# A change to a kernel

A Trainium2 kernel in Tile. Each change is traced through the code before it is run; then its result is given, and at the end why.

## The inputs

From the reference program:

~~~python
D_MODEL = 1024
BATCH = 1
SEQ = 256
DEPTH = 1
HEAD_DIM = 64
BLK = 128
NEG_INF = -1e30
SWA_WINDOW = 128
A_Q_HEADS = 4
A_KV_HEADS = 2
A_GROUP = A_Q_HEADS // A_KV_HEADS
A_COLS = (A_Q_HEADS + 2 * A_KV_HEADS) * HEAD_DIM
DILATED_PAIRS = ((128, 1), (512, 4), (2048, 16))
B_N_GROUPS = len(DILATED_PAIRS)
B_HEADS_PER_GROUP = 4
B_HEADS = B_N_GROUPS * B_HEADS_PER_GROUP
B_COLS = 3 * B_HEADS * HEAD_DIM
SEQ_ALIGN = BLK * max(d for _, d in DILATED_PAIRS)
C_HEADS = 8
C_NOPE = 64
C_ROPE = 32
C_V = 64
Q_LORA = 256
KV_LORA = 128
ROPE_THETA = 10000.0
C_COLS = Q_LORA + KV_LORA + C_ROPE
N_IN = A_COLS + B_COLS + C_COLS
D_MIX = A_Q_HEADS * HEAD_DIM + B_HEADS_PER_GROUP * HEAD_DIM + C_HEADS * C_V
N_BUCKETS = 32
MAX_DISTANCE = 2048
N_BIAS_HEADS = A_Q_HEADS + B_HEADS
N_GROUPS = 4
EXPERTS_PER_GROUP = 8
N_EXPERTS = N_GROUPS * EXPERTS_PER_GROUP
TOP_K = 2
D_EXPERT = 256
ROW_BLK = 256
DEEPNORM_ALPHA = (2 * DEPTH) ** 0.25
DEEPNORM_BETA = (8 * DEPTH) ** -0.25
def setup_inputs(seed=0):
    out = dict(first_inputs(seed))
    for name, value in second_inputs(seed + 1).items():
        if name != "x":
            out[name + "_2"] = value
    return out
def setup_inputs(seed=0):
    import zlib
    import numpy as np
    out = dict(_drawn_inputs(seed))
    spreads = {}
    factors = {'sinks': 7.357,
     'rel_bias': 2.99,
     'mla_q_norm': 4.641,
     'b_route_group': 4.45,
     'gqa_q_norm_2': 8.0,
     'gqa_k_norm_2': 8.0,
     'mem_norm_2': 8.0,
     'diff_lambda_2': 2.882,
     'diff_subln_2': 8.0,
     'b_route_expert': 2.982}
    for name, (base, spread) in spreads.items():
        noise = np.random.default_rng([zlib.crc32(name.encode()), seed]).standard_normal(out[name].shape)
        drawn = base * np.exp(spread * noise) if base else spread * noise
        out[name] = __import__('jax').numpy.asarray(drawn.astype(out[name].dtype))
    for name, factor in factors.items():
        out[name] = (out[name] * factor).astype(out[name].dtype)
    return out
~~~

## The kernel

This version passes the check below. Parts that the changes do not touch are left out, as marked.

~~~python
import math
from contextlib import ExitStack
import numpy as np
import concourse.bass as bass
import concourse.tile as tile
from concourse import mybir
from concourse._compat import with_exitstack
F32 = mybir.dt.float32
F32R = mybir.dt.float32r
I32 = mybir.dt.int32
AF = mybir.ActivationFunctionType
OP = mybir.AluOpType
AX = mybir.AxisListType
PSUM = bass.MemoryType.PSUM
DRAM = bass.MemoryType.DRAM
NEG = -1e30
# ... lines 17 to 28 stand in the diff
    nc.scalar.preload_act_table_set("natural_log_exp_and_others")
    cp = ctx.enter_context(tc.tile_pool(name="cp", bufs=1))
# ... lines 31 to 34 left out
    def dump(name, ap):
        if dbg is not None and name in dbg:
            nc.gpsimd.dma_start(dbg[name], ap)
    def ps(tag, cols=512):
        t = pp.tile([128, 512], F32, tag=tag, name="ps_" + tag, bufs=2)
        return t[:, :cols]
    def g8(dt=F32, shape=(128, 8, 256)):
        return gp.tile(list(shape), dt, tag="g8", name="g8", bufs=4)
    def g4(dt=F32, shape=(128, 4, 256)):
        return gp.tile(list(shape), dt, tag="g4", name="g4", bufs=6)
    stream = []
    for i in range(13):
# ... lines 47 to 59 stand in the diff
    rings = {"a": ring_a}
# ... lines 61 to 71 stand in the diff
            if len(src.shape) == 2 and src.shape[0] == 2:
                for i in range(2):
                    nc.sync.dma_start(t[:, i * 1024:(i + 1) * 1024], src[i:i + 1, :].to_broadcast([128, 1024]))
            else:
                nc.sync.dma_start(t[:, :src.shape[1]], src)
            held.append((t, r))
            st["next"] += 1
    def take():
        t, r = held[st["take"]]
        st["take"] += 1
        free.append(r)
        return t
    xres = cp.tile([128, 2, 1024], F32)
    cst = cp.tile([128, C_END], F32)
    vec = cp.tile([128, V_END], F32)
    dl = cp.tile([128, 2, 4, 32], F32)
    lam = cp.tile([128, 2], F32)
    ones = cp.tile([128, 128], F32)
    eps5 = 1e-5
    eps6 = 1e-6
    ident = cst[:, C_ID:C_ID + 128]
# ... lines 93 to 95 left out
    tri = cst[:, C_TRI:C_TRI + 128]
    bones = cst[:, C_BO:C_BO + 128]
# ... lines 98 to 103 stand in the diff
        return vec[:, i:i + n]
    def rstd_wide(pool, src, scale, eps, n, bufs=2):
        v = pool.tile([128, n], F32, tag="rv", name="rv", bufs=bufs)
        r = pool.tile([128, n], F32, tag="rr", name="rr", bufs=bufs)
        q = pool.tile([128, n], F32, tag="rq", name="rq", bufs=bufs)
        nc.vector.tensor_scalar(v, src, scale, eps, op0=OP.mult, op1=OP.add)
        nc.scalar.activation(r, v, AF.Ln)
        nc.scalar.activation(r, r, AF.Exp, scale=-0.5)
        nc.scalar.activation(q, r, AF.Square)
        nc.vector.scalar_tensor_tensor(q, q, -0.5, v, op0=OP.mult, op1=OP.mult)
        nc.vector.scalar_tensor_tensor(r, q, 1.5, r, op0=OP.add, op1=OP.mult)
        return r
    def rstd_small(pool, src, scale, eps, n):
        v = pool.tile([128, n], F32, tag="sv", name="sv", bufs=4)
        r = pool.tile([128, n], F32, tag="sr", name="sr", bufs=4)
        nc.gpsimd.tensor_scalar(v, src, scale, eps, op0=OP.mult, op1=OP.add)
        nc.gpsimd.tensor_tensor(r, v, mhalf[:, :n], op=OP.pow)
        return r
    def split(hi, lo, src, eng=None):
        nc.scalar.activation(hi, src, AF.Copy)
        (eng or nc.vector).tensor_tensor(lo, src, hi.bitcast(F32), op=OP.subtract)
    def mm3(o, lh, ll, rh, rl, first, last, shared=False):
        nc.tensor.matmul(o, lh, rh, start=first, stop=False, skip_group_check=shared)
        nc.tensor.matmul(o, lh, rl, start=False, stop=False, skip_group_check=shared)
# ... lines 128 to 133 stand in the diff
        return hi, lo
    def project(xh, xl, kind, eng=None):
        t = take()
        p = ps("acc")
        pv = [p[:, 0:256], p[:, 256:512]]
        for u in range(2):
            hi, lo = split_unit(t[:, u * 1024:(u + 1) * 1024], 4, eng)
# ... lines 141 to 151 left out
    def to_features(dst_cb, src):
        for kk in range(4):
            pt = ps("t")
            for j in range(2):
                k = 2 * kk + j
                for b in range(2):
                    nc.tensor.transpose(pt[:, j * 256 + b * 128:j * 256 + b * 128 + 128],
                                        src[:, b, k * 128:(k + 1) * 128], ident)
            dst_cb(kk, pt.rearrange("p (j t) -> p j t", j=2))
    def rope(pool, dst, p, cos, sin, scale=1.0):
        t1 = pool.tile([128, 256], F32, tag="rp1", name="rp1", bufs=2)
        t2 = pool.tile([128, 256], F32, tag="rp2", name="rp2", bufs=2)
        nc.vector.scalar_tensor_tensor(t1, p, scale, cos, op0=OP.mult, op1=OP.mult)
        nc.vector.stream_shuffle(t2, p, SWAP16)
        nc.vector.scalar_tensor_tensor(t2, t2, scale, sin, op0=OP.mult, op1=OP.mult)
        dst(t1, t2)
    def spread(dst, i):
        for c in range(2):
            p = ps("o")
            for k in range(4):
                nc.tensor.matmul(p[:, k * 128:k * 128 + 128], col(i + 4 * c + k).to_broadcast([128, 128]), ident,
                                 start=True, stop=True)
            nc.scalar.activation(dst[:, c * 512:c * 512 + 512], p, AF.Copy)
    def pool_scale(x, s):
# ... lines 176 to 183 stand in the diff
        nc.sync.dma_start(cst, a["cst"])
        oth = otl = None
# ... lines 186 to 188 left out
        nc.sync.dma_start(relb, a["rel"])
        nc.sync.dma_start(tb[0:32, 0:384], a["oneh"])
# ... lines 191 to 202 stand in the diff
            nc.vector.tensor_tensor(tb[0:16, 768:1152], pb, tb[0:16, 384:768], op=OP.add)
            bd = dr.tile([16, 384], F32)
            nc.scalar.dma_start(bd, tb[0:16, 768:1152])
            bias = w.tile([128, 16, 256], F32, name="bias")
            bsrc = bd[:]
            for j in range(4):
                nc.scalar.dma_start(bias[32 * j:32 * j + 32],
# ... lines 210 to 215 left out
        def attend(heads, dst):
# ... lines 217 to 221 left out
            for groups, sink in heads:
# ... lines 223 to 225 left out
                nm = w.tile([128, 2], F32, tag="nm", name="nm", bufs=4)
# ... lines 227 to 238 left out
            for i, (groups, sink) in enumerate(heads):
                sb, nm = sbs[i], nms[i]
# ... lines 241 to 252 left out
            for g in range(n):
                pTs = []
                for i, sb in enumerate(sbs):
                    pt = ps("t", 384)
# ... lines 257 to 275 left out
        sq = g4(shape=(128, 3, 256))
# ... lines 277 to 285 left out
        m1 = ps("o", 256)
        nc.tensor.matmul(m1, ones, sq[:, 0, :], start=True, stop=False)
        nc.tensor.matmul(m1, ones, sq[:, 1, :], start=False, stop=True)
        m2 = ps("o", 256)
# ... lines 290 to 293 left out
        rk = rstd_wide(w, m2, 1.0 / 128, eps6, 256, 1)
# ... lines 295 to 300 left out
        qa = w.tile([128, 2, 256], F32)
# ... lines 302 to 310 left out
        pt = ps("t", 256)
# ... lines 312 to 314 left out
        bias = make_bias()
# ... lines 316 to 321 left out
        for u in range(2):
            n = 4 if u == 0 else 2
            hi, lo = split_unit(uq[:, u * 1024:u * 1024 + n * 256], n)
            for i in range(n):
# ... lines 326 to 332 left out
                else:
                    def put(t1, t2, i=i):
                        for h in range(4):
                            r = slice(32 * h, 32 * h + 32)
                            nc.vector.tensor_tensor(q96[64:96, 4 * i + h, :], t1[r], t2[r], op=OP.add)
                    rope(w, put, p, cosl, sinl, sc)
        hi, lo = split_unit(ukv[:, :1024])
# ... lines 340 to 347 left out
        nc.scalar.activation(k96[64:96, :, :], kr[64:96].rearrange("p (o t) -> p o t", o=1).to_broadcast([32, 8, 256]),
                             AF.Copy)
        for b in range(2):
            p = ps("acc", 512)
            tk = slice(b * 128, b * 128 + 128)
            mm3(p, ch[:, 2, tk], cl[:, 2, tk], fh[:, 512:], fl[:, 512:], True, True)
# ... lines 354 to 365 stand in the diff
            kb = w.tile([128, 3, 256], F32, tag="kb", name="kb", bufs=2)
            vb = w.tile([128, 2, 256], F32, tag="vb", name="vb", bufs=2)
            p = project(xh, xl, "f")
            nc.scalar.activation(qb[:, 0, :], p[0], AF.Copy, scale=0.125)
            nc.vector.tensor_scalar(qb[:, 1, :], p[1], 0.125, None, op0=OP.mult)
            latent(2 * hp)
            p = project(xh, xl, "f")
# ... lines 373 to 381 left out
            if hp == 0:
                v3 = w.tile([128, 2, 256], F32)
                p = project(xh, xl, "t")
                nc.scalar.activation(v3[:, 0, :], p[0], AF.Copy)
                nc.vector.tensor_copy(v3[:, 1, :], p[1])
            pair = []
            for j in range(2):
                h = 2 * hp + j
                r = slice(64 * j, 64 * j + 64)
# ... lines 391 to 397 stand in the diff
    mv = kp.tile([128, 2, 2, 256], F32)
    e2 = ctx.enter_context(ExitStack())
    w = e2.enter_context(tc.tile_pool(name="b2", bufs=1))
# ... lines 401 to 418 stand in the diff
        if l == 1:
            free.append(keep)
        t = take()
        for i in range(2):
            p = ps("acc", 256)
            for k in range(8):
                nc.tensor.matmul(p, t[:, k * 256 + i * 128:k * 256 + i * 128 + 128], mn[:, k, :],
                                 start=k == 0, stop=k == 7)
            nc.scalar.activation(mkT[:, l, i, :], p, AF.Copy)
        feed()
        t = take()
        for i in range(2):
            p = ps("acc", 256)
            for k in range(8):
                nc.tensor.matmul(p, mn[:, k, i * 128:i * 128 + 128], t[:, k * 256:k * 256 + 256],
                                 start=k == 0, stop=k == 7)
            nc.scalar.activation(mv[:, l, i, :], p, AF.Copy)
        feed()
    st6 = w.tile([128, 2, 4, 6], F32)
    for c in range(4):
        p = project(oth, otl, "t")
        cs = slice(c * 256, c * 256 + 256)
# ... lines 441 to 470 stand in the diff
        def sm(n, name, **kw):
            return w.tile([128, 2, n], F32, tag=name, name=name, **kw)
        def bc(t, n):
            return t.to_broadcast([128, 2, n])
        def io(n):
            return iota[:, :n].rearrange("p (o n) -> p o n", o=1).to_broadcast([128, 2, n])
        def first_max(src, n, tag):
            mx = sm(1, tag + "mx")
            nc.vector.tensor_reduce(mx, src, axis=AX.X, op=OP.max)
            c = sm(n, tag + "c")
            nc.vector.tensor_tensor(c, src, bc(mx, n), op=OP.is_lt)
            nc.vector.scalar_tensor_tensor(c, c, 64.0, io(n), op0=OP.mult, op1=OP.add)
            ix = sm(1, tag + "ix")
            nc.vector.tensor_reduce(ix, c, axis=AX.X, op=OP.min)
            oh = sm(n, tag + "oh")
            nc.vector.tensor_tensor(oh, io(n), bc(ix, n), op=OP.is_equal)
# ... lines 487 to 537 stand in the diff
        nc.vector.tensor_tensor(e2_, m2, m1, op=OP.subtract)
        nc.scalar.activation(e2_, e2_, AF.Exp)
        w1 = sm(1, "w1")
        w2 = sm(1, "w2")
        nc.vector.tensor_scalar(w1, e2_, 1.0, None, op0=OP.add)
        nc.vector.reciprocal(w1, w1)
        nc.vector.tensor_tensor(w2, e2_, w1, op=OP.mult)
# ... lines 545 to 551 stand in the diff
            for i in range(2):
                nc.gpsimd.tensor_tensor(dp[:, l, i, :], dl[:, l, 2 * i, :], dl[:, l, 2 * i + 1, :], op=OP.mult)
        nc.vector.tensor_reduce(ds_, dp.rearrange("p a b c -> p (a b) c"), axis=AX.X, op=OP.add)
        nc.scalar.activation(ds_, ds_, AF.Exp)
        for l in range(2):
# ... lines 557 to 604 stand in the diff
            for half in range(2):
# ... lines 606 to 614 stand in the diff
            h = w.tile([128, 256], F32, tag="h", name="h", bufs=2)
            nc.scalar.activation(sg, gu[:, 0:256], AF.Exp, scale=-1.0)
            nc.vector.tensor_scalar(sg, sg, 1.0, None, op0=OP.add)
# ... lines 618 to 620 left out
            pt = ps("t", 256)
            for i in range(2):
                nc.tensor.transpose(pt[:, i * 128:i * 128 + 128], h[:, i * 128:i * 128 + 128], ident)
# ... lines 624 to 630 stand in the diff
                    for j in range(4):
                        nc.tensor.matmul(dn[32 * j:32 * j + 32], ht[:, i, 32 * j:32 * j + 32],
                                         ws[j][:, i * 1024 + c * 512:i * 1024 + c * 512 + 512],
# ... lines 634 to 665 stand in the diff
                                nc.vector.tensor_scalar(t32[:, b, :], iota, ctr, None, op0=OP.is_equal)
# ... lines 667 to 676 stand in the diff
                                        c0 = k * 256 + f * 128
                                        nc.tensor.matmul(p, wt[:, c0:c0 + 128], x1t[:, k, :], start=k == 0, stop=k == 7)
                                    if part == 0:
                                        nc.scalar.activation(hs[:, f, :], p, AF.Exp, scale=-1.0)
                                        nc.vector.tensor_scalar(hs[:, f, :], hs[:, f, :], 1.0, None, op0=OP.add)
# ... lines 682 to 688 stand in the diff
                                    for f in range(2):
                                        nc.tensor.matmul(p, hs[:, f, b * 128:b * 128 + 128],
                                                         wt[:, f * 1024 + c * 512:f * 1024 + c * 512 + 512],
                                                         start=f == 0, stop=f == 1)
# ... lines 693 to 698 stand in the diff
        st2 = w.tile([128, 2, 2, 6], F32)
# ... lines 700 to 702 left out
        layer_norm(nc, w, acc, xres, st2, ln2, eps5, rstd_small)
    dump("x2", xres)
# ... lines 705 to 709 left out
    for l in range(2):
        li = 0.8 - 0.6 * math.exp(-0.3 * l)
        xh, xl = g8(F32R), g8(F32R)
        xn = w.tile([128, 2, 1024], F32, tag="on", name="xn")
# ... lines 714 to 728 left out
        on = w.tile([128, 8, 256], F32, tag="on", name="on")
# ... lines 730 to 740 left out
        def soft(q, k):
# ... lines 742 to 745 left out
            nm = w.tile([128, 2], F32, tag="nm", name="nm", bufs=8)
# ... lines 747 to 753 left out
        def pv(es, vs):
            pTs = []
            for i, e in enumerate(es):
                pt = ps("t", 512)
# ... lines 758 to 773 left out
        def diff_pair(i):
# ... lines 775 to 786 left out
            sq = w.tile([128, 256], F32, tag="sq", name="sq", bufs=2)
# ... lines 788 to 801 left out
            sq = w.tile([128, 256], F32, tag="sq", name="sq", bufs=2)
# ... lines 803 to 856 left out
        y = w.tile([128, 2, 1024], F32, tag="on", name="y")
# ... lines 858 to 862 left out
                j = w.tile([128, 256], F32, tag="sq", name="sq", bufs=2)
# ... lines 864 to 867 left out
        nc.vector.tensor_reduce(ss, s4, axis=AX.X, op=OP.add)
# ... lines 869 to 874 left out
def layer_norm(nc, w, x, dst, st6, gb, eps, rstd_small):
    for b in range(2):
        mvt = w.tile([128, 2], F32, tag="lnm", name="lnm", bufs=2)
        nc.vector.bn_aggr(mvt, st6[:, b].rearrange("p a b -> p (a b)"))
        r = rstd_small(w, mvt[:, 1:2], 1.0, eps, 1)
        nc.vector.scalar_tensor_tensor(x[:, b, :], x[:, b, :], mvt[:, 0:1], gb[:, 0:1024], op0=OP.subtract, op1=OP.mult)
        nc.vector.scalar_tensor_tensor(dst[:, b, :], x[:, b, :], r, gb[:, 1024:2048], op0=OP.mult, op1=OP.add)
# ... lines 882 to 885 left out
def _constants():
# ... lines 887 to 895 left out
    cl, sl = tables(t)
# ... lines 897 to 913 left out
def _pack(i):
    A = {k: np.asarray(v) for k, v in i.items()}
# ... lines 916 to 926 left out
    qa = np.concatenate([h * 64 + r(64) for h in (0, 2, 1, 3)])
    cols = [C + r(256), np.concatenate([C + 256 + r(128)] + [C + 384 + r(32)] * 4), qa, 256 + r(256)]
    hpc = []
    for hp in range(2):
# ... lines 931 to 934 left out
    for hp, (q, k, v) in enumerate(hpc):
        cols += [np.concatenate(z) for z in ((q[0], q[1]), (q[2], k[0]), (k[1], k[2]), (v[0], v[1]))]
        if hp == 0:
            cols.append(np.concatenate([hpc[0][2][2], hpc[1][2][2]]))
    o["w1"] = slots(A["w_in"][0], cols)
    uq = A["w_uq"][0].reshape(2, 128, 8, 96)
    tiles = [uq[:, :, 2 * j:2 * j + 2, :64] for j in range(4)] + [uq[:, :, 4 * j:4 * j + 4, 64:] for j in range(2)]
# ... lines 942 to 948 stand in the diff
    wg = A["w_expert_gate"][0].reshape(8, 4, 8, 128, 256).transpose(0, 1, 3, 2, 4).reshape(8, 4, 128, 2048)
    wu = A["w_expert_up"][0].reshape(8, 4, 8, 128, 256).transpose(0, 1, 3, 2, 4).reshape(8, 4, 128, 2048)
    wd = A["w_expert_down"][0].reshape(8, 4, 2, 128, 1024).transpose(0, 1, 3, 2, 4).reshape(8, 4, 128, 2048)
    o["we"] = np.concatenate([wg, wu, wd], 1)
    o["memt"] = kmaj(A["mem_2"][0].T).reshape(128, 2048)
    o["wkv"] = np.stack([slots(A["w_mem_kv_2"][l], [r(256), 256 + r(256)]) for l in range(2)])
    offs = np.cumsum([0, 384, 384, 384, 384, 384, 128, 128, 384, 256, 256])
    dq, dk, dv, dg, gq, gk, gv, gg, mq, mg = [z + r(n) for z, n in zip(offs, (384, 384, 384, 384, 384, 128, 128, 384, 256, 256))]
    pair = np.concatenate([np.concatenate([j * 64 + r(64), (3 + j) * 64 + r(64)]) for j in range(3)])
# ... lines 958 to 965 left out
    rows = np.concatenate([r(384), 384 + pair, r(768, 1024)])
    o["wo2"] = np.stack([slots(A["w_out_2"][l][rows], [c * 256 + r(256) for c in range(4)]) for l in range(2)])
    o["ln"] = np.concatenate([A["ln1_g"], A["ln1_b"], A["ln2_g"], A["ln2_b"], A["post_norm_2"]])
    o["dl"] = A["diff_lambda_2"].reshape(1, 256)
    v = np.zeros((128, V_END), f)
    v[:, V_PRE:V_PRE + 16] = A["pre_norm_2"].reshape(16, 128).T
    v[:, V_MEM:V_MEM + 16] = A["mem_norm_2"].reshape(16, 128).T
    v[:, V_QN:V_QN + 2] = A["mla_q_norm"].reshape(2, 128).T
# ... lines 974 to 981 stand in the diff
    o["cst"], o["oneh"], o["bmask"] = _constants()
# ... lines 983 to 996 left out
~~~

## The check

Each version is built for the chip and then run in the instruction-level simulator with its race detector on. The run must end, and the outputs must be finite and agree with the reference within bounds. A version can fail by a data race, a semaphore race, a deadlock, NaN or inf, wrong values, a read of memory that it has not written, or a refusal by the build. The simulator fills memory that was never written with NaN and refuses most reads of bytes that still belong to an earlier tile. Tile gives a tile its slot at its first write; tiles of one tag take their slots in the order in which the code first writes them, while other ready work may be reordered; a deadlock over slots is found when the kernel is built. The race detector takes semaphore waits and drains, with what follows from them, as order. Queue order serves between TensorE's matmuls and transposes, except in the row-tile case below; on another engine it does not order a compute instruction's write after an earlier compute instruction's read, whatever the distance. It also counts as data races, when nothing orders them, two engines on one PSUM bank and 32-partition quadrant, reads included; two matmuls from different row tiles of one tiling mode into one bank and quadrant; and two Pool instructions in which different Q7 cores both read or both write the same 16 partitions, the cores being counted from each operand's start partition. A wait on an engine's compute instruction covers its earlier compute instructions. Most reads of SBUF or PSUM bytes last written under another tensor's name are refused, padding included.

## Change 1, to the kernel above

~~~diff
--- before.py
+++ after.py
@@ -17,12 +17,15 @@
 ALPHA = 2.0 ** 0.25
 CAP = 32
 RING_A = 6
-RING_B = 6
+RING_B = 7
+RING_G = 2
+MEM_AT = (2, 4)
+DENSE_AT = 5
 SWAP16 = [(i + 16) % 32 for i in range(32)]
 C_ID, C_CL, C_SL, C_CA, C_SA, C_CM, C_TRI, C_BO, C_IO = 0, 128, 384, 640, 896, 1152, 1408, 1536, 1664
 C_END = 1696
-V_PRE, V_MEM, V_QN, V_KVN, V_SUB, V_GQ, V_GK, V_BR, V_SINK, V_LN2 = 0, 16, 32, 34, 35, 37, 39, 41, 42, 46
-V_END = 62
+V_PRE, V_MEM, V_QN, V_KVN, V_SUB, V_GQ, V_GK, V_SINK, V_LN1, V_LN2 = 0, 16, 32, 34, 35, 37, 39, 41, 45, 61
+V_END = 77
 @with_exitstack
 def kernel_body(ctx: ExitStack, tc: tile.TileContext, a: dict, out: bass.AP, dbg=None):
     nc = tc.nc
@@ -47,13 +50,15 @@
         stream.append(a["w1"][i])
         if i == 3:
             stream += [a["wuq"], a["wukv"]]
-    stream.append(a["memt"])
     stream += [a["wo1"][i] for i in range(4)]
     stream.append(a["ln"][0:2])
+    last_g = len(stream) + 24
     for g in range(8):
-        if g < 2:
-            stream += [a["wkv"][g, s] for s in range(2)]
         stream += [a["we"][g, s] for s in range(12)]
+        if g == MEM_AT[0]:
+            stream.append(a["memt"])
+        if g in MEM_AT:
+            stream += [a["wkv"][MEM_AT.index(g), s] for s in range(2)]
     last_moe = len(stream)
     for l in range(2):
         stream += [a["w2"][l, s] for s in range(12)] + [a["wo2"][l, s] for s in range(4)]
@@ -61,11 +66,13 @@
     held, free = [], ["a"] * RING_A
     st = {"next": 0, "take": 0, "lo": 0}
     def new_slot(r):
+        if r == "g":
+            return g8(shape=(128, 2048))
         return rings[r].tile([128, 2048], F32, tag="ring_" + r, name="ring_" + r)
     def feed():
         while free and st["next"] < len(stream):
             r = free.pop(0)
-            if r == "b" and st["next"] >= last_moe:
+            if (r == "b" and st["next"] >= last_moe) or (r == "g" and st["next"] >= last_g):
                 continue
             src = stream[st["next"]]
             t = new_slot(r)
@@ -98,6 +105,7 @@
     iota = cst[:, C_IO:C_IO + 32]
     mhalf = cp.tile([128, 2], F32)
     wr = cp.tile([128, 8, 36], F32)
+    br = cp.tile([128, 36], F32)
     nc.vector.memset(mhalf, -0.5)
     nc.vector.memset(ones, 1.0)
     def col(i, n=1):
@@ -128,6 +136,11 @@
         nc.tensor.matmul(o, ll, rh, start=False, stop=last, skip_group_check=shared)
     def split_unit(src, n=4, eng=None):
         hi, lo = g4(F32R), g4(F32R)
+        if st["take"] == 1:
+            v = src.rearrange("p (k c) -> p k c", k=n)
+            for k in range(0, n, 2):
+                split(hi[:, k:k + 2, :], lo[:, k:k + 2, :], v[:, k:k + 2, :])
+            return hi, lo
         st["lo"] += 1
         eng = eng or (nc.gpsimd if st["lo"] % 3 == 0 else nc.vector)
         split(hi[:, :n, :], lo[:, :n, :], src.rearrange("p (k c) -> p k c", k=n), eng)
@@ -176,8 +189,12 @@
         nc.gpsimd.tensor_scalar(x, x, s, 1.0, op0=OP.mult, op1=OP.mult)
     with ExitStack() as e1:
         xt = g8()
+        w0 = new_slot(free.pop(0))
+        held.append((w0, "a"))
+        st["next"] = 1
         for u in range(2):
             nc.sync.dma_start(xt[:, 4 * u:4 * u + 4, :], a["xt"][:, 4 * u:4 * u + 4, :])
+            nc.sync.dma_start(w0[:, 1024 * u:1024 * u + 1024], stream[0][:, 1024 * u:1024 * u + 1024])
         hold, free[:] = free[1:], free[:1]
         feed()
         nc.sync.dma_start(vec, a["vec"])
@@ -191,12 +208,9 @@
         nc.sync.dma_start(tb[0:16, 384:768], a["bmask"])
         free[:] = hold
         feed()
-        nc.scalar.dma_start(dl.rearrange("p a b c -> p (a b c)"), a["dl"].to_broadcast([128, 256]))
-        nc.scalar.dma_start(xres, a["x"])
-        nc.scalar.dma_start(wr, a["wr"])
         xh, xl = g8(F32R), g8(F32R)
-        for u in range(2):
-            split(xh[:, 4 * u:4 * u + 4, :], xl[:, 4 * u:4 * u + 4, :], xt[:, 4 * u:4 * u + 4, :])
+        for u in range(4):
+            split(xh[:, 2 * u:2 * u + 2, :], xl[:, 2 * u:2 * u + 2, :], xt[:, 2 * u:2 * u + 2, :])
         def make_bias():
             pb = ps("s", 384)[:16]
             nc.tensor.matmul(pb, relb, tb[0:32, 0:384], start=True, stop=True)
@@ -354,12 +368,16 @@
             nc.vector.tensor_copy(vc[:, b, :], p)
         feed()
         oth, otl = g8(F32R), g8(F32R)
+        nc.sync.dma_start(xres, a["x"])
+        nc.sync.dma_start(dl.rearrange("p a b c -> p (a b c)"), a["dl"].to_broadcast([128, 256]))
+        nc.sync.dma_start(wr, a["wr"])
+        nc.sync.dma_start(br, a["br"].to_broadcast([128, 36]))
         for i in range(2):
             attend([([(qa[64 * j:64 * j + 64, i, :], ka[64 * j:64 * j + 64], bias[:, i + 2 * j, :],
                        va[:, :, 64 * j:64 * j + 64])], col(V_SINK + i + 2 * j)) for j in range(2)], i)
         def latent(i):
             attend([([(q96[:, h, :], k96[:, h, :], causal, vc[:, :, h * 64:h * 64 + 64])], None)
-                    for h in (2 * i, 2 * i + 1)], 4 + i)
+                    for h in (2 * i, 2 * i + 1)], 2 + i)
         v3 = None
         for hp in range(2):
             qb = w.tile([128, 3, 256], F32, tag="qb", name="qb", bufs=2)
@@ -391,7 +409,7 @@
                 vs = [vb[:, :, g * 128 + 64 * j:g * 128 + 64 * j + 64] for g in range(2)]
                 vs.append(v3[:, :, h * 64:h * 64 + 64])
                 pair.append(([(qb[r, g, :], kb[r, g, :], bias[:, 4 + 4 * g + h, :], vs[g]) for g in range(3)], None))
-            attend(pair, 2 + hp)
+            attend(pair, 6 + hp)
         dump("oth", oth.bitcast(F32))
     kp = ctx.enter_context(tc.tile_pool(name="kp", bufs=1))
     mkT = kp.tile([128, 2, 2, 256], F32)
@@ -401,18 +419,21 @@
     rings["b"] = e2.enter_context(tc.tile_pool(name="ring_b", bufs=RING_B))
     free += ["b"] * RING_B
     feed()
-    mt = take().rearrange("p (k t) -> p k t", k=8)
-    keep = free.pop()
-    p = ps("s", 256)
-    for u in range(2):
-        sq = g4()
-        nc.scalar.activation(sq, mt[:, 4 * u:4 * u + 4, :], AF.Square)
-        for k in range(4):
-            c = 4 * u + k
-            nc.tensor.matmul(p, ones, sq[:, k, :], start=c == 0, stop=c == 7)
-    rm = rstd_wide(w, p, 1.0 / 1024, eps6, 256, 1)
-    nc.gpsimd.tensor_tensor(mt, mt, rm.rearrange("p (o t) -> p o t", o=1).to_broadcast([128, 8, 256]), op=OP.mult)
-    def memory(l):
+    def normed_memory():
+        slot = take()
+        keep = free.pop()
+        mt = slot.rearrange("p (k t) -> p k t", k=8)
+        p = ps("s", 256)
+        for u in range(2):
+            sq = g4()
+            nc.scalar.activation(sq, mt[:, 4 * u:4 * u + 4, :], AF.Square)
+            for k in range(4):
+                c = 4 * u + k
+                nc.tensor.matmul(p, ones, sq[:, k, :], start=c == 0, stop=c == 7)
+        rm = rstd_wide(w, p, 1.0 / 1024, eps6, 256, 1)
+        nc.gpsimd.tensor_tensor(mt, mt, rm.rearrange("p (o t) -> p o t", o=1).to_broadcast([128, 8, 256]), op=OP.mult)
+        return mt, keep
+    def memory(l, mt, keep):
         mn = g8()
         for k in range(8):
             nc.scalar.activation(mn[:, k, :], mt[:, k, :], AF.Copy, scale=col(V_MEM + 8 * l + k))
@@ -441,30 +462,39 @@
         for b in range(2):
             nc.vector.scalar_tensor_tensor(xres[:, b, cs], xres[:, b, cs], ALPHA, p[b], op0=OP.mult, op1=OP.add)
             nc.vector.bn_stats(st6[:, b, c, :], xres[:, b, cs])
-    layer_norm(nc, w, xres, xres, st6, take(), eps5, rstd_small)
-    feed()
-    dump("x1", xres)
+    z = g8(shape=(128, 2, 1024))
+    for b in range(2):
+        mvt = w.tile([128, 2], F32, tag="lnm", name="lnm", bufs=2)
+        nc.vector.bn_aggr(mvt, st6[:, b].rearrange("p a b -> p (a b)"))
+        r = rstd_small(w, mvt[:, 1:2], 1.0, eps5, 1)
+        nc.vector.tensor_scalar(z[:, b, :], xres[:, b, :], mvt[:, 0:1], r, op0=OP.subtract, op1=OP.mult)
     if True:
-        def features():
-            xt_ = g8()
-            def put_t(kk, p):
-                if kk % 2:
-                    nc.vector.tensor_copy(xt_[:, 2 * kk:2 * kk + 2, :], p)
+        x1t = g8()
+        def put_z(kk, p):
+            for j in range(2):
+                k = 2 * kk + j
+                if j:
+                    nc.vector.tensor_scalar(x1t[:, k, :], p[:, j, :], col(V_LN1 + k), col(V_LN1 + 8 + k),
+                                            op0=OP.mult, op1=OP.add)
                 else:
-                    nc.scalar.activation(xt_[:, 2 * kk:2 * kk + 2, :], p, AF.Copy)
-            to_features(put_t, xres)
-            return xt_
-        x1t = features()
-        lgp = ps("s", 256)[:36]
+                    nc.scalar.activation(x1t[:, k, :], p[:, j, :], AF.Identity, scale=col(V_LN1 + k),
+                                         bias=col(V_LN1 + 8 + k))
+        to_features(put_z, z)
+        ln1 = take()
+        for b, e in ((0, nc.vector), (1, nc.gpsimd)):
+            e.tensor_tensor(z[:, b, :], z[:, b, :], ln1[:, 0:1024], op=OP.mult)
+            e.tensor_tensor(xres[:, b, :], z[:, b, :], ln1[:, 1024:2048], op=OP.add)
+        feed()
+        lp = ps("s", 72).rearrange("p (b e) -> p b e", b=2)
         for k in range(8):
-            nc.tensor.matmul(lgp, wr[:, k, :], x1t[:, k, :], start=k == 0, stop=k == 7)
-        lgt = w.tile([36, 256], F32)
-        nc.scalar.activation(lgt, lgp, AF.Identity, bias=vec[0:36, V_BR:V_BR + 1])
-        lp = ps("t", 72)
-        for b in range(2):
-            nc.tensor.transpose(lp[:, b * 36:b * 36 + 36], lgt[:, b * 128:b * 128 + 128], ident[0:36, 0:36])
+            for b in range(2):
+                nc.tensor.matmul(lp[:, b, :], x1t[:, k, b * 128:b * 128 + 128], wr[:, k, :],
+                                 start=k == 0 and b == 0, stop=k == 7, skip_group_check=True)
         lg = w.tile([128, 2, 36], F32)
-        nc.vector.tensor_copy(lg, lp.rearrange("p (b e) -> p b e", b=2))
+        nc.vector.tensor_tensor(lg, lp, br.rearrange("p (o e) -> p o e", o=1).to_broadcast([128, 2, 36]), op=OP.add)
+        dump("x1", xres)
+        free.extend(["g"] * RING_G)
+        feed()
         acc = g8(shape=(128, 2, 1024))
         for b in range(2):
             nc.gpsimd.tensor_scalar(acc[:, b, :], xres[:, b, :], ALPHA, 1.0, op0=OP.mult, op1=OP.mult)
@@ -487,51 +517,44 @@
             return mx, ix, oh
         gl = lg[:, :, 0:4]
         gm, gi, go = first_max(gl, 4, "g")
+        pen = sm(4, "pen")
+        nc.vector.tensor_scalar(pen, go, 0.5, 4e38 / 2, op0=OP.subtract, op1=OP.mult)
+        el = sm(32, "el")
+        for b in range(2):
+            nc.vector.tensor_tensor(el[:, b, :].rearrange("p (g e) -> p g e", g=4),
+                                    lg[:, b, 4:36].rearrange("p (g e) -> p g e", g=4),
+                                    pen[:, b, :].rearrange("p (g o) -> p g o", o=1).to_broadcast([128, 4, 8]), op=OP.min)
+        m1, i1, o1 = first_max(el, 32, "t1")
+        el2 = sm(32, "el2")
+        nc.vector.scalar_tensor_tensor(el2, o1, -2e38, el, op0=OP.mult, op1=OP.add)
+        m2, i2, o2 = first_max(el2, 32, "t2")
+        sel, slot = [o1, o2], []
+        so = sm(32, "so")
+        nc.vector.tensor_tensor(so, sel[0], sel[1], op=OP.add)
+        cum = ps("s", 64)
+        nc.tensor.matmul(cum, tri, so.rearrange("p b e -> p (b e)"), start=True, stop=False, skip_group_check=True)
+        nc.tensor.matmul(cum[:, 32:64], ones, so[:, 0, :], start=False, stop=True, skip_group_check=True)
+        cumv = cum.rearrange("p (b e) -> p b e", b=2)
+        over = sm(32, "over")
+        nc.vector.tensor_scalar(over, cumv, float(CAP), 1e6, op0=OP.is_ge, op1=OP.mult)
+        cums = sm(32, "cums")
+        nc.vector.scalar_tensor_tensor(cums, io(32), 32.0, cumv, op0=OP.mult, op1=OP.add)
+        nc.vector.tensor_tensor(cums, cums, over, op=OP.add)
+        for j in range(2):
+            c = sm(32, "ck%d" % j)
+            nc.vector.tensor_tensor(c, cums, sel[j], op=OP.mult)
+            s = sm(1, "sl%d" % j)
+            nc.vector.tensor_reduce(s, c, axis=AX.X, op=OP.add)
+            slot.append(s)
+        cnt = ps("o", 32)
+        nc.tensor.matmul(cnt, ones, so[:, 0, :], start=True, stop=False)
+        nc.tensor.matmul(cnt, ones, so[:, 1, :], start=False, stop=True)
+        most = w.tile([128, 1], I32)
+        nc.vector.tensor_reduce(most, cnt, axis=AX.X, op=OP.max)
         ge = sm(4, "ge")
         nc.vector.tensor_tensor(ge, gl, bc(gm, 4), op=OP.subtract)
         nc.scalar.activation(ge, ge, AF.Exp)
         pg = sm(1, "pg")
-        el4 = w.tile([128, 2, 4, 8], F32)
-        for b in range(2):
-            nc.vector.tensor_tensor(el4[:, b], lg[:, b, 4:36].rearrange("p (g e) -> p g e", g=4),
-                                    go[:, b, :].rearrange("p (g o) -> p g o", o=1).to_broadcast([128, 4, 8]), op=OP.mult)
-        el = sm(8, "el")
-        nc.vector.tensor_reduce(el, el4.rearrange("p b g e -> p b e g"), axis=AX.X, op=OP.add)
-        m1, i1, o1 = first_max(el, 8, "t1")
-        el2 = sm(8, "el2")
-        nc.vector.scalar_tensor_tensor(el2, o1, -3e38, el, op0=OP.mult, op1=OP.add)
-        m2, i2, o2 = first_max(el2, 8, "t2")
-        sel, rank, slot, ids = [], [], [], []
-        for ix, nm in ((i1, "a"), (i2, "b")):
-            idn = sm(1, "id" + nm)
-            nc.vector.scalar_tensor_tensor(idn, gi, 8.0, ix, op0=OP.mult, op1=OP.add)
-            o = sm(32, "o32" + nm)
-            nc.vector.tensor_tensor(o, io(32), bc(idn, 32), op=OP.is_equal)
-            ids.append(idn)
-            sel.append(o)
-        so = sm(32, "so")
-        nc.vector.tensor_tensor(so, sel[0], sel[1], op=OP.add)
-        cum = ps("s", 96)
-        nc.tensor.matmul(cum[:, 0:32], tri, so[:, 0, :], start=True, stop=True)
-        nc.tensor.matmul(cum[:, 32:64], ones, so[:, 0, :], start=True, stop=False)
-        nc.tensor.matmul(cum[:, 32:64], tri, so[:, 1, :], start=False, stop=True)
-        nc.tensor.matmul(cum[:, 64:96], ones, so[:, 0, :], start=True, stop=False)
-        nc.tensor.matmul(cum[:, 64:96], ones, so[:, 1, :], start=False, stop=True)
-        cumv = cum[:, 0:64].rearrange("p (b e) -> p b e", b=2)
-        for j in range(2):
-            c = sm(32, "ck%d" % j)
-            nc.vector.tensor_tensor(c, cumv, sel[j], op=OP.mult)
-            rk = sm(1, "rk%d" % j)
-            nc.vector.tensor_reduce(rk, c, axis=AX.X, op=OP.add)
-            s = sm(1, "sl%d" % j)
-            nc.vector.scalar_tensor_tensor(s, ids[j], 32.0, rk, op0=OP.mult, op1=OP.add)
-            over = sm(1, "ov%d" % j)
-            nc.vector.tensor_scalar(over, rk, float(CAP), 1e6, op0=OP.is_ge, op1=OP.mult)
-            nc.vector.tensor_tensor(s, s, over, op=OP.add)
-            slot.append(s)
-            rank.append(rk)
-        most = w.tile([128, 1], I32)
-        nc.vector.tensor_reduce(most, cum[:, 64:96], axis=AX.X, op=OP.max)
         nc.vector.tensor_reduce(pg, ge, axis=AX.X, op=OP.add)
         nc.vector.reciprocal(pg, pg)
         e2_ = sm(1, "e2")
@@ -545,7 +568,6 @@
         nc.vector.tensor_tensor(w1, w1, pg, op=OP.mult)
         nc.vector.tensor_tensor(w2, w2, pg, op=OP.mult)
         dump("slots", slot[0])
-        memory(0)
         dp = w.tile([128, 2, 2, 32], F32)
         ds_ = w.tile([128, 4], F32)
         for l in range(2):
@@ -557,48 +579,48 @@
             li = 0.8 - 0.6 * math.exp(-0.3 * l)
             nc.vector.scalar_tensor_tensor(lam[:, l:l + 1], ds_[:, 2 * l:2 * l + 1], li,
                                            ds_[:, 2 * l + 1:2 * l + 2], op0=OP.add, op1=OP.subtract)
-        io256 = w.tile([128, 256], F32)
-        nc.gpsimd.iota(io256, pattern=[[1, 256]], base=0, channel_multiplier=0, allow_small_or_imprecise_dtypes=True)
-        xg = oh = wsl = None
+        io128 = w.tile([128, 128], F32)
+        nc.gpsimd.iota(io128, pattern=[[1, 128]], base=0, channel_multiplier=0, allow_small_or_imprecise_dtypes=True)
+        def features(dst):
+            def put(kk, p):
+                nc.vector.tensor_copy(dst[:, 2 * kk:2 * kk + 2, :], p)
+            to_features(put, xres)
+            return dst
         for g in range(8):
-            if g % 2 == 0:
-                oh = w.tile([128, 2, 256], F32, tag="oh", name="oh", bufs=2)
-                woh = w.tile([128, 2, 256], F32, tag="woh", name="woh", bufs=1)
-                sg1, sg2 = sm(1, "sg1", bufs=2), sm(1, "sg2", bufs=2)
-                for sgj, sj in ((sg1, slot[0]), (sg2, slot[1])):
-                    nc.vector.tensor_scalar(sgj, sj, -128.0 * g, None, op0=OP.add)
-                for b in range(2):
-                    nc.vector.tensor_scalar(woh[:, b, :], io256, sg1[:, b, :], None, op0=OP.is_equal)
-                    nc.vector.scalar_tensor_tensor(oh[:, b, :], io256, sg2[:, b, :], woh[:, b, :],
-                                                   op0=OP.is_equal, op1=OP.add)
-                xg = g8()
-                for kk in range(4):
-                    p = ps("t", 512)
-                    for j in range(2):
-                        for b in range(2):
-                            k = 2 * kk + j
-                            nc.tensor.matmul(p[:, j * 256:j * 256 + 256], xres[:, b, k * 128:k * 128 + 128], oh[:, b, :],
-                                             start=b == 0, stop=b == 1)
-                    pr = p.rearrange("p (j t) -> p j t", j=2)
-                    if kk % 2:
-                        nc.vector.tensor_copy(xg[:, 2 * kk:2 * kk + 2, :], pr)
-                    else:
-                        nc.scalar.activation(xg[:, 2 * kk:2 * kk + 2, :], pr, AF.Copy)
-                for b in range(2):
-                    tmp = w.tile([128, 256], F32, tag="tmp", name="tmp")
-                    nc.vector.tensor_scalar(tmp, io256, sg2[:, b, :], w2[:, b, :], op0=OP.is_equal, op1=OP.mult)
-                    nc.vector.scalar_tensor_tensor(woh[:, b, :], woh[:, b, :], w1[:, b, :], tmp, op0=OP.mult, op1=OP.add)
-                wsl = w.tile([128, 2], F32, tag="wsl", name="wsl", bufs=2)
-                pw = ps("o", 8)
-                for j in range(2):
+            oh = w.tile([128, 2, 128], F32, tag="oh", name="oh", bufs=2)
+            woh = w.tile([128, 2, 128], F32, tag="woh", name="woh", bufs=2)
+            sg1, sg2 = sm(1, "sg1", bufs=2), sm(1, "sg2", bufs=2)
+            for sgj, sj in ((sg1, slot[0]), (sg2, slot[1])):
+                nc.vector.tensor_scalar(sgj, sj, -128.0 * g, None, op0=OP.add)
+            for b in range(2):
+                nc.vector.tensor_scalar(woh[:, b, :], io128, sg1[:, b, :], None, op0=OP.is_equal)
+                nc.vector.scalar_tensor_tensor(oh[:, b, :], io128, sg2[:, b, :], woh[:, b, :],
+                                               op0=OP.is_equal, op1=OP.add)
+            xg = g4(shape=(128, 8, 128))
+            for kk in range(2):
+                p = ps("t", 512)
+                for j in range(4):
+                    k = 4 * kk + j
                     for b in range(2):
-                        nc.tensor.matmul(pw[:, j:j + 1], woh[:, b, j * 128:j * 128 + 128], ones[:, 0:1],
+                        nc.tensor.matmul(p[:, j * 128:j * 128 + 128], xres[:, b, k * 128:k * 128 + 128], oh[:, b, :],
                                          start=b == 0, stop=b == 1)
-                nc.vector.tensor_copy(wsl, pw[:, 0:2])
-            gc = (g % 2) * 128
+                pr = p.rearrange("p (j t) -> p j t", j=4)
+                if kk % 2:
+                    nc.vector.tensor_copy(xg[:, 4 * kk:4 * kk + 4, :], pr)
+                else:
+                    nc.scalar.activation(xg[:, 4 * kk:4 * kk + 4, :], pr, AF.Copy)
+            for b in range(2):
+                tmp = w.tile([128, 128], F32, tag="tmp", name="tmp")
+                nc.vector.tensor_scalar(tmp, io128, sg2[:, b, :], w2[:, b, :], op0=OP.is_equal, op1=OP.mult)
+                nc.vector.scalar_tensor_tensor(woh[:, b, :], woh[:, b, :], w1[:, b, :], tmp, op0=OP.mult, op1=OP.add)
+            wsl = w.tile([128, 1], F32, tag="wsl", name="wsl", bufs=2)
+            pw = ps("o", 8)
+            for b in range(2):
+                nc.tensor.matmul(pw[:, 0:1], woh[:, b, :], ones[:, 0:1], start=b == 0, stop=b == 1)
+            nc.vector.tensor_copy(wsl, pw[:, 0:1])
             pt = ps("t", 256)
             for b in range(2):
-                nc.tensor.transpose(pt[:, b * 128:b * 128 + 128], oh[:, b, gc:gc + 128], ident)
+                nc.tensor.transpose(pt[:, b * 128:b * 128 + 128], oh[:, b, :], ident)
             oht = w.tile([128, 2, 128], F32R, tag="oht", name="oht", bufs=2)
             nc.scalar.activation(oht, pt.rearrange("p (b t) -> p b t", b=2), AF.Copy)
             gu = ps("s", 512)
@@ -606,9 +628,8 @@
                 ws = [take() for _ in range(4)]
                 for k in range(8):
                     for j in range(4):
-                        c0 = gc + 32 * j
                         nc.tensor.matmul(gu[32 * j:32 * j + 32, half * 256:half * 256 + 256],
-                                         xg[:, k, c0:c0 + 32], ws[j][:, k * 256:k * 256 + 256],
+                                         xg[:, k, 32 * j:32 * j + 32], ws[j][:, k * 256:k * 256 + 256],
                                          start=k == 0, stop=k == 7)
                 feed()
             sg = w.tile([128, 256], F32, tag="sg", name="sg", bufs=2)
@@ -624,7 +645,6 @@
             ht = w.tile([128, 2, 128], F32, tag="ht", name="ht", bufs=2)
             nc.scalar.activation(ht, pt.rearrange("p (b t) -> p b t", b=2), AF.Copy)
             ws = [take() for _ in range(4)]
-            ws_g = wsl[:, g % 2:g % 2 + 1]
             for c in range(2):
                 dn = ps("acc", 512)
                 for i in range(2):
@@ -634,32 +654,29 @@
                                          start=i == 0, stop=i == 1)
                 cs = slice(c * 512, c * 512 + 512)
                 yy = g4(F32R, (128, 2, 512))
-                nc.scalar.activation(yy[:, 0, :], dn, AF.Copy, scale=ws_g)
-                nc.vector.scalar_tensor_tensor(yy[:, 1, :], dn, ws_g, yy[:, 0, :].bitcast(F32),
+                nc.scalar.activation(yy[:, 0, :], dn, AF.Copy, scale=wsl)
+                nc.vector.scalar_tensor_tensor(yy[:, 1, :], dn, wsl, yy[:, 0, :].bitcast(F32),
                                                op0=OP.mult, op1=OP.subtract)
                 for b in range(2):
                     p = ps("o", 512)
                     nc.tensor.matmul(p, oht[:, b, :], yy[:, 0, :], start=True, stop=False)
                     nc.tensor.matmul(p, oht[:, b, :], yy[:, 1, :], start=False, stop=True)
                     nc.vector.tensor_tensor(acc[:, b, cs], acc[:, b, cs], p, op=OP.add)
-            feed()
-            if g == 0:
-                memory(1)
-            if g == 1:
+            if g == DENSE_AT:
                 over = nc.values_load(most[0:1, 0:1], min_val=0, max_val=512) > CAP
                 with tc.If(over):
-                    x1t = features()
+                    x1t = features(g8())
                     wov = sm(32, "wov")
                     t32 = sm(32, "t32")
                     ctr = w.tile([128, 1], F32, tag="ctr", name="ctr")
                     nc.vector.memset(ctr, 0.0)
                     for j, wj in ((0, w1), (1, w2)):
                         f = sm(1, "fo%d" % j)
-                        nc.vector.tensor_scalar(f, rank[j], float(CAP), None, op0=OP.is_ge)
+                        nc.vector.tensor_scalar(f, slot[j], 1e6, None, op0=OP.is_ge)
                         nc.vector.tensor_tensor(f, f, wj, op=OP.mult)
                         nc.vector.tensor_tensor(t32 if j else wov, sel[j], bc(f, 32), op=OP.mult)
                     nc.vector.tensor_tensor(wov, wov, t32, op=OP.add)
-                    with tc.For_i(0, 8) as g:
+                    with tc.For_i(0, 8) as eg:
                         for j in range(4):
                             wc = w.tile([128, 2, 1], F32, tag="wc", name="wc")
                             for b in range(2):
@@ -667,10 +684,10 @@
                                 nc.vector.tensor_tensor(t32[:, b, :], t32[:, b, :], wov[:, b, :], op=OP.mult)
                             nc.vector.tensor_reduce(wc, t32, axis=AX.X, op=OP.add)
                             nc.vector.tensor_scalar(ctr, ctr, 1.0, None, op0=OP.add)
-                            hs = w.tile([128, 2, 256], F32, tag="hs", name="hs")
+                            hs = g4(shape=(128, 2, 256))
                             for part in range(2):
                                 wt = g8(shape=(128, 2048))
-                                nc.sync.dma_start(wt, a["we"][g, 4 * part + j])
+                                nc.sync.dma_start(wt, a["we"][eg, 4 * part + j])
                                 for f in range(2):
                                     p = ps("s", 256)
                                     for k in range(8):
@@ -682,7 +699,7 @@
                                         nc.vector.reciprocal(hs[:, f, :], hs[:, f, :])
                                     nc.vector.tensor_tensor(hs[:, f, :], hs[:, f, :], p, op=OP.mult)
                             wt = g8(shape=(128, 2048))
-                            nc.sync.dma_start(wt, a["we"][g, 8 + j])
+                            nc.sync.dma_start(wt, a["we"][eg, 8 + j])
                             for b in range(2):
                                 for c in range(2):
                                     p = ps("acc", 512)
@@ -693,6 +710,11 @@
                                     cs = slice(c * 512, c * 512 + 512)
                                     nc.vector.scalar_tensor_tensor(acc[:, b, cs], p, wc[:, b, :], acc[:, b, cs],
                                                                    op0=OP.mult, op1=OP.add)
+            feed()
+            if g == MEM_AT[0]:
+                mt, keep = normed_memory()
+            if g in MEM_AT:
+                memory(MEM_AT.index(g), mt, keep)
         ln2 = g8(shape=(128, 2048))
         for i in range(2):
             spread(ln2[:, i * 1024:i * 1024 + 1024], V_LN2 + 8 * i)
@@ -942,7 +964,7 @@
     o["wuq"] = np.concatenate([t.reshape(2, 128, 128).transpose(1, 0, 2).reshape(128, 256) for t in tiles], 1)
     ukv = A["w_ukv"][0].reshape(128, 8, 128)
     o["wukv"] = np.concatenate([ukv[:, :, :64].reshape(128, 512), ukv[:, :, 64:].reshape(128, 512)], 1)
-    rows = np.concatenate([qa, r(256, 1024)])
+    rows = np.concatenate([qa, r(512, 1024), r(256, 512)])
     o["wo1"] = slots(A["w_out"][0][rows], [c * 256 + r(256) for c in range(4)])
     o["rel"] = A["rel_bias"]
     o["wr"] = kmaj(np.concatenate([A["w_route_group"][0], A["w_route_expert"][0].transpose(1, 0, 2).reshape(1024, 32)], 1))
@@ -974,8 +996,8 @@
     v[:, V_KVN:V_KVN + 1] = A["mla_kv_norm"].reshape(1, 128).T
     for z, n in ((V_SUB, "diff_subln_2"), (V_GQ, "gqa_q_norm_2"), (V_GK, "gqa_k_norm_2")):
         v[:, z:z + 2] = np.concatenate([A[n], A[n]], 1).T
-    v[0:4, V_BR] = A["b_route_group"][0]
-    v[4:36, V_BR] = A["b_route_expert"][0].reshape(32)
+    o["br"] = np.concatenate([A["b_route_group"][0], A["b_route_expert"][0].reshape(32)])[None]
+    v[:, V_LN1:V_LN1 + 16] = np.concatenate([A["ln1_g"], A["ln1_b"]]).reshape(16, 128).T
     v[:, V_LN2:V_LN2 + 16] = np.concatenate([A["ln2_g"], A["ln2_b"]]).reshape(16, 128).T
     v[:, V_SINK:V_SINK + 4] = A["sinks"]
     o["vec"] = v
~~~

### Trace

**1. Hunks in order.**
- Constants: `RING_B` 7, `RING_G` 2, `MEM_AT`, `DENSE_AT`; `V_BR` removed, `V_LN1` 45, `V_LN2` 61, `V_END` 77.
- Stream: `memt` and `wkv` move behind groups 2 and 4; `last_g` added.
- `new_slot`/`feed`: ring "g" draws from tag `g8` (4 slots).
- New tile `br`.
- `split_unit`: two-chunk splits for the first weight.
- `w0` loaded by hand; `xt` split in four; `xres`, `dl`, `wr` loads move to the sync queue, and the new `br` load is issued there too.
- `attend` destinations 2+i and 6+hp, with `rows` permuted.
- `normed_memory`, `memory(l, mt, keep)`.
- LN1 rewritten: `z` (g8), `x1t`, `ln1`; logits into one "s" bank.
- Routing: `pen`, `el` 32 wide, `el2`, `cum`, `cums`, `cnt`.
- Per-group gather: `xg` in g4; dense branch moved to g == 5.
- Packing of `br`, `V_LN1`.

**2. Vec columns and permutation.** Sinks occupy 41..44, LN1 45..60, LN2 61..76, total 77. Old chunk order: A (0,1), B (2,3), C (4..7). New: A 0,1; latent 2+i for i = 0..3 gives 2..5; B 6,7. `rows = [qa, r(512, 1024), r(256, 512)]` puts C's 512 rows at chunks 2..5 and B's at 6,7. The two agree.

**3. Stream against takes.** Items: 15 (w1, wuq, wukv), 4 wo1, ln: 20, so `last_g` = 44. Experts g0 20..31, g1 32..43, g2 44..55, memt 56, wkv0 57,58, g3, g4, wkv1, g5... Takes: 4 projects, `ln1`, 12 per group, then after g = 2 `normed_memory` (56) and `memory(0)` (57, 58); after g = 4 `memory(1)`. Orders match. `keep` holds one ring token from g = 2 to `if l == 1: free.append(keep)`, leaving 12 for takes of four. `mt` is last read in `memory(1)` before the token returns; a later load into that slot depends on those reads, which depend on nothing later in the stream. Is the slot count enough? Live tiles per ring never exceed its tokens: 6 and 7.

**4. Tag g8, four slots.** `z` is written after the last matmuls that read `oth`, `otl`. `x1t` takes a released slot. At `free.extend(["g"] * RING_G)`, `oth`, `otl` are dead; two g loads and `acc` need three slots beside `z` and `x1t`. `z` dies at the `ln1` adds, `x1t` at the `lp` matmuls; neither depends on the loads. Afterwards `acc` plus two g tiles are live; a refill takes the fourth slot or waits on matmuls of an already loaded tile. Tokens are dropped at next ≥ 44, so the last g tile holds an item ≤ 43, consumed in group 1. At `memory(0)`: `acc`, `mn`. At g == 5: `acc`, `x1t`, `wt` rotating in two. No cycle forms.

**5. Tag g4, six slots.** `xg` is [128, 8, 128] fp32, 4096 bytes, equal to [128, 4, 256]. Per group: `xg` and two `yy`. `xg` dies after the `gu` matmuls. `hs` adds four inside the branch, one per `j`, `sq` two. At most three or four are needed together.

**6. First weight.** `split_unit` with `st["take"] == 1` runs for u = 0, 1 of the first `project`; k = 0, 2 cover chunks 0..3 of `hi`, `lo`. `w0` has both halves written by the two DMAs, and `held[0]` is `w0` with `next` = 1. The index bookkeeping holds.

**7. LN1.** `z = (xres − mean)·r`; transposed, chunk k has feature k·128+p on partition p, and `col(V_LN1 + k)` holds g[k·128+p], `+8+k` the bias. In `put_z` ScalarE and VectorE read one PSUM bank; Tile serialises two engines on one bank within a tensor. `z` is overwritten after the transposes read it, a tracked dependency. The GpSimd pair for b = 1 works on SBUF only, all operands from partition 0.

**8. Logits bank.** (k0,b0) has start and clears the bank's bits on all four quadrants; (k0,b1) finds columns 36..71 clear and overwrites; later trips add. The Trainium skill, "PSUM — Partial Sum Buffer", gives this idiom for disjoint columns. `cum`: first matmul writes 0..63 with start, the second adds block 0's totals to 32..63. This equals the old prefix counts. `br` is written whole by its DMA before the read.

**9. Masking magnitudes.** `pen = (go − 0.5)·(4e38/2)`: +1e38 in the chosen group, −1e38 elsewhere. `el = min(lg, pen)` gives the logit or −1e38. In `first_max`, ties break by index and values stay small. `el2 = o1·(−2e38) + el`: the winner is in the chosen group, so about −2e38, finite under 3.4e38. Others: 0·(−2e38) + el. `m2` is the second logit of the group; `m2 − m1` is small. No inf arises, and 2e38 is a legal fp32 immediate.

**10. Slots.** `cums = 32·e + rank + over`; times one-hot and summed gives the slot, max 1023 + or ≥ 1e6 on overflow, exact below 2^24. Group g matches slot − 128g in 0..127; an overflowed slot minus 896 remains far above 127. `slot[j] ≥ 1e6` is true exactly when rank ≥ 32. Each VectorE instruction takes a single PSUM tensor (`cumv`, `cnt`, `lp`). The name `over` is rebound at g == 5 after its last use as a tile.

**11. Gather bank.** In `p`, group j has b = 0 start, b = 1 stop, finished before j+1 clears bits; data of earlier columns stay. All matmuls use 128 contraction rows, one row tile. `pw[:, 0:1]` is written and only that column read. PSUM tags remain acc, t, s, o with two buffers: 8 banks. `cnt` ("o") dies at `most`.

**12. Dense branch before `feed()`.** Is a ring slot awaited inside the `If`? Its loads use g8 only. `xres` is unchanged until the last `layer_norm`, so `features(g8())` reads LN1 output. `eg` no longer shadows `g`, so `g in MEM_AT` sees an integer. The branch adds into `acc` at a different point; addition order alone changes.

**13. Space.** Ring b grows 8192 bytes, `br` 144, `vec` 60 before padding. Pool b2 shrinks: `oh` 2048, `hs` 2048, `tmp` 512, `io` 512, `lgt` 1024; `woh` level; `el`, `el2`, `over`, `cums` add under 1.3 KiB, `el4` and `o32` drop. Net growth is about 3 KiB in phase 2. `br` also adds to phase 1. The total depends on lines left out.

**14. Moved loads.** `xres`, `dl`, `wr`, `br` are issued on the sync queue before first reads in phase 2; they write fresh tiles and wait on no earlier access to them. Whether lines left out read `xres` earlier is not shown.

**15. Weighing.** No printed line leads to a certain fault. Ranked residual risks: SBUF space from the seventh ring slot, then a slot cycle on g8. The riskiest new access is the ring "g" load into g8 beside `z`, `x1t`, `acc`; `(r == "g" and st["next"] >= last_g)` ends it before `mn` and the dense branch need the slots. The forecast is a pass.

Verdict before the run: it passes the check (chance of passing: 70 in 100).

### Result

The version passed the check.

## Why change 1 passed

A near version deadlocked:

~~~text
DeadlockException: Deadlock detected!
Tile ring_b_3385 (needed by I-3326, BassTileConditionalBlock from kernel.py::652) is waiting for a slot of tag 'ring_b' (without tag= or offset=, a tile's tag is its name) of pool 'ring_b' (bufs=7); only 4 of that tag's slots are held (by ring_b_3106, ring_b_3108, ring_b_3130, ring_b_3212), but this control-flow block can't start until as many are free as its body uses.
If the tiles on a line above must be live at the same time, raise bufs= for their tag or give some of them another tag.
  line 1000, in kernel: with tile.TileContext(nc, schedule_with_timeline_sim=True) as tc:
~~~

From that version to this one (the hunks that bear on the fault; 11 others are left out):

~~~diff
--- before.py
+++ after.py
@@ -53,4 +53,5 @@
     stream += [a["wo1"][i] for i in range(4)]
     stream.append(a["ln"][0:2])
+    last_g = len(stream) + 24
     for g in range(8):
         stream += [a["we"][g, s] for s in range(12)]
@@ -72,5 +73,5 @@
         while free and st["next"] < len(stream):
             r = free.pop(0)
-            if r != "a" and st["next"] >= last_moe:
+            if (r == "b" and st["next"] >= last_moe) or (r == "g" and st["next"] >= last_g):
                 continue
             src = stream[st["next"]]
@@ -651,5 +666,5 @@
                 over = nc.values_load(most[0:1, 0:1], min_val=0, max_val=512) > CAP
                 with tc.If(over):
-                    x1t = features(new_slot(free[0]).rearrange("p (k t) -> p k t", k=8))
+                    x1t = features(g8())
                     wov = sm(32, "wov")
                     t32 = sm(32, "t32")
@@ -672,5 +687,5 @@
                             hs = g4(shape=(128, 2, 256))
                             for part in range(2):
-                                wt = new_slot(free[1])
+                                wt = g8(shape=(128, 2048))
                                 nc.sync.dma_start(wt, a["we"][eg, 4 * part + j])
                                 for f in range(2):
@@ -684,5 +699,5 @@
                                         nc.vector.reciprocal(hs[:, f, :], hs[:, f, :])
                                     nc.vector.tensor_tensor(hs[:, f, :], hs[:, f, :], p, op=OP.mult)
-                            wt = new_slot(free[1])
+                            wt = g8(shape=(128, 2048))
                             nc.sync.dma_start(wt, a["we"][eg, 8 + j])
                             for b in range(2):
~~~

The tightest place is the dense branch at `g == DENSE_AT`. The deciding rule comes from the message: a control-flow block "can't start until as many are free as its body uses" of a tag's slots.

The near version drew the branch's tiles from the rings, through `new_slot(free[0])` and `new_slot(free[1])`: one `x1t` and 4 × 3 `wt`. Four of the 7 `ring_b` slots were held. The holders were likely prefetched weights that are read only after the block, so they could never be released. The message does not print how many slots the body needs, only that I-3326 waited for one for `ring_b_3385`.

This version uses `features(g8())` and `wt = g8(shape=(128, 2048))`, so the body takes no ring slot. The earlier passing kernel also drew these tiles from g8, and no stream load used that tag there.

Here ring "g" borrows g8, and `(r == "g" and st["next"] >= last_g)` ends the loan. With `last_g` = 20 + 24 = 44, every "g" tile is consumed by group 1. At the branch only `acc` holds one of the 4 slots.

The combination of g8 in the branch with no cutoff was not run. The simulator pass settles nothing about the chip.

The trace in hindsight. Steps 12 and 4 decided it: the branch's loads use g8 only, and `last_g` empties that tag in time. The trace never stated the entry rule for a block, so "`wt` rotating in two" was a guess about the builder.

Step 4 is false in "a refill takes the fourth slot". By the printed token count (20 takes, 13 tokens), the "g" tiles load items 33 and 34. Their tokens return at `next` = 47 ≥ 44 and are dropped, so no refill occurs.

Steps 2, 6, 13 and 14 rested on left-out lines (`attend`, `project`, pool totals, `xres` reads). The result settles SBUF space and the g8 cycle for the build.

To carry over. When a `tc.If` body allocates tiles from a tag that a prefetch stream also uses, list the slots held at the block's entry by tiles read only after it. As the message puts it, the block can't start until as many of the tag's slots are free as its body uses.
